# A change to a kernel

A Trainium2 kernel in raw Bass. Each change is traced through the code before it is run; then its result is given, and at the end why.

## The inputs

From the reference program:

~~~python
D_MODEL = 1024
BATCH = 1
SEQ = 256
DEPTH = 2
BRANCH_WIDTH = 512
N_BRANCHES = 3
SWA_Q_HEADS = 8
SWA_KV_HEADS = 2
SWA_GROUP = SWA_Q_HEADS // SWA_KV_HEADS
SWA_HEAD_DIM = BRANCH_WIDTH // SWA_Q_HEADS
WINDOW = 128
N_BUCKETS = 32
MAX_DISTANCE = 128
CONV_CHANNELS = BRANCH_WIDTH
CONV_WIDTH = 31
MLA_HEADS = 8
MLA_Q_RANK = 256
MLA_KV_RANK = 128
MLA_NOPE_DIM = 64
MLA_ROPE_DIM = 32
MLA_V_DIM = BRANCH_WIDTH // MLA_HEADS
ROPE_THETA = 10000.0
Q_BLOCK = 128
D_FF = 4 * D_MODEL
EPS = 1e-6
NEG_INF = -1e30
IN_SPLIT_SIZES = (
    SWA_Q_HEADS * SWA_HEAD_DIM,
    SWA_KV_HEADS * SWA_HEAD_DIM,
    SWA_KV_HEADS * SWA_HEAD_DIM,
    2 * CONV_CHANNELS,
    MLA_Q_RANK,
    MLA_KV_RANK,
    MLA_ROPE_DIM,
    N_BRANCHES * D_MODEL,
)
IN_COLS = sum(IN_SPLIT_SIZES)
IN_SPLIT_POINTS = tuple(sum(IN_SPLIT_SIZES[: i + 1]) for i in range(len(IN_SPLIT_SIZES) - 1))
DEPTH_2 = 1
GRID_W = 64
CTX_LEN = 256
H_RET = 4
RET_DK = 128
RET_DV = 128
RET_W = H_RET * RET_DV
def setup_inputs(seed=0):
    out = dict(first_inputs(seed))
    for name, value in second_inputs(seed + 1).items():
        if name != "x":
            out[name + "_2"] = value
    return out
def setup_inputs(seed=0):
    import zlib
    import numpy as np
    out = dict(_drawn_inputs(seed))
    spreads = {}
    factors = {'swa_sinks': 5.902,
     'g_q_norm': 4.025,
     'g_kv_norm': 3.303,
     'b_conv_ln': 3.579,
     'norm_mix_post_2': 4.203,
     'norm_ffn_post_2': 6.246,
     'gdn_a_log_2': 2.812,
     'ret_gn_w_2': 4.008,
     'gdn_norm_w_2': 4.677}
    for name, (base, spread) in spreads.items():
        noise = np.random.default_rng([zlib.crc32(name.encode()), seed]).standard_normal(out[name].shape)
        drawn = base * np.exp(spread * noise) if base else spread * noise
        out[name] = jnp.asarray(drawn.astype(out[name].dtype))
    for name, factor in factors.items():
        out[name] = (out[name] * factor).astype(out[name].dtype)
    return out
~~~

## The kernel

This version passes the check below. Parts that the changes do not touch are left out, as marked.

~~~python
from contextlib import ExitStack
import numpy as np
import concourse.bass as bass
import concourse.mybir as mybir
ALU = mybir.AluOpType
ACT = mybir.ActivationFunctionType
AX = mybir.AxisListType
F32 = mybir.dt.float32
I32 = mybir.dt.int32
F32R = mybir.dt.float32r
P = 128
D = 1024
T = 256
KT = D // P
LAYERS = 2
# ... lines 16 to 18 left out
CONV_W = 31
N_BUCKETS = 32
FF_TILES = 32
SEG = ((0, 128), (128, 384))
CHUNK = 4096
SLOTS = 4
MOD_CHUNKS = 12
LAYER_CHUNKS = 32
MIX_CHUNKS = 16
# ... lines 28 to 57 left out
def tables():
# ... lines 59 to 66 left out
    half = N_BUCKETS // 2
    thr = [b if b <= half else int(np.ceil(half * (128 / half) ** ((b - half) / half) - 1e-9))
# ... lines 69 to 79 left out
    for n in range(7):
        b = 1 << n
        pair = (i[:, None] // (2 * b)) == (i[None, :] // (2 * b))
        low = pair & ((i[:, None] // b) % 2 == 1) & ((i[None, :] // b) % 2 == 0)
# ... lines 84 to 95 left out
PAIRS = (["x_norm", "q0", "q1", "kv", "cq", "ckv"] + [f"u{i}" for i in range(4)] + ["c_norm"]
         + [f"qup{i}" for i in range(4)] + [f"kup{i}" for i in range(4)] + ["vup0", "vup1"]
         + [f"gate{i}" for i in range(12)][:10] + ["conv_mean", "gate10", "conv_var", "gate11"]
         + [f"branch{i}" for i in range(12)] + [f"out{i}" for i in range(4)] + ["mlp_norm"]
         + [f"up{i}" for i in range(16)] + [f"down{i}" for i in range(4)])
# ... lines 101 to 103 left out
def at(l, per_layer, n):
    return l * per_layer + n
def build(nc, stream, experts, params_once, params_layer, consts, positions, ctx_t, x_t, small, wt_rows, out):
    with ExitStack() as ctx:
        def sb(name, shape, dt=F32):
            return ctx.enter_context(nc.sbuf_tensor(name, shape, dt))
        def sem(name):
            return ctx.enter_context(nc.semaphore(name))
        ps = ctx.enter_context(nc.psum_tensor("ps", [P, 8, 512], F32))
        mem_at = -(-nc.sbuf_base // 32) * 32
        mem = sb("mem", [P, SLOTS * CHUNK + ARENA])
        ring = mem[:, 0:SLOTS * CHUNK].rearrange("p (s n) -> p s n", s=SLOTS)
        arena = mem[:, SLOTS * CHUNK:]
        def placed(name, at_, dims, dt=F32R):
            return nc.alloc_sbuf_tensor_at(name, [P, *dims], dt, offset=mem_at + 4 * at_)
        xT = sb("xT", [P, KT, T])
        cst = sb("cst", [P, CP_FIRST])
        vec = sb("vec", [P, VP_COLS])
        lay_all = sb("lay_all", [P, LAYERS, LP_COLS])
# ... lines 123 to 125 left out
        def carve(at_, *dims):
            n = int(np.prod(dims))
            v = arena[:, at_:at_ + n]
            if len(dims) == 1:
                return v
            names = "abc"[:len(dims)]
# ... lines 132 to 138 stand in the diff
        cqT = carve(9728, 2, T)
        ckvT = carve(10240, 2, T)
        csq = carve(24568, 3, T)
        qcat = carve(10752, HEADS, T)
        kcat = carve(12800, HEADS, T)
        vm = carve(14848, 2, 512)
        yT = carve(15872, 12, T)
        upad = carve(18944, 4, T + CONV_W - 1)
        conv = carve(20088, 4, T)
# ... lines 148 to 157 stand in the diff
        pos_f = carve(0, T + 2)
        dist = relu[:, 0, 0:384]
        reached = probs[:, 0, :]
# ... lines 161 to 163 left out
        half_w = sb("half_w", [P, 4 * CONV_W])
# ... lines 165 to 171 left out
        def L_(name, k):
            return lay[:, LP[name] + k:LP[name] + k + 1]
        s_load = sem("inputs_loaded")
        landed = [sem(f"chunk_landed_{s}") for s in range(SLOTS)]
        used = [sem(f"chunk_used_{s}") for s in range(SLOTS)]
        full = [sem(f"bank_full_{b}") for b in range(2)]
        free = [sem(f"bank_free_{b}") for b in range(2)]
        v_chain = sem("vector_step")
        a_chain = sem("scalar_step")
        s_ones = sem("ones_set")
# ... lines 182 to 188 stand in the diff
        s_sq = sem("squares_ready")
        s_var = sem("variance_ready")
        s_std = sem("deviation_ready")
        s_h = sem("h_ready")
# ... lines 193 to 205 left out
        s_pv = sem("heads_done")
        s_y = sem("y_copied")
        s_cv = sem("conv_done")
# ... lines 209 to 220 stand in the diff
            def __init__(self, eng, s):
                self.eng, self.s, self.n = eng, s, 0
            def __call__(self, ins):
# ... lines 224 to 229 left out
        def bank_of(name):
            return PAIR_AT[name] % 2
        def pair(name):
            return ps[:, bank_of(name), :].rearrange("p (h t) -> p h t", h=2)
        def wait_free(eng, name, l):
            eng.wait_ge(free[bank_of(name)], at(l, BANK_PAIRS, PAIR_AT[name] // 2 + 1))
        def wait_read(eng, name, l):
            eng.wait_ge(free[bank_of(name)], at(l, BANK_PAIRS, PAIR_AT[name] // 2 + 2))
        def wait_full(eng, name, l):
            eng.wait_ge(full[bank_of(name)], at(l, BANK_PAIRS, PAIR_AT[name] // 2 + 1))
        def wait_chunk(pe, l, c):
            pe.wait_ge(landed[c % SLOTS], at(l, 16 * LAYER_CHUNKS // SLOTS, 16 * (MOD_CHUNKS // SLOTS + c // SLOTS + 1)))
        NCHUNK = MOD_CHUNKS + LAYERS * LAYER_CHUNKS + MIX_CHUNKS
# ... lines 243 to 283 left out
        gu_mem = placed("gate_up_weights", 0, [2, CHUNK], F32)
# ... lines 285 to 378 left out
        def bank2(name, *dims):
            v = ps[:, b2(name), :]
# ... lines 381 to 394 left out
        def second_tensor(pe):
            pend = [SLOTS - 1]
            chunk_at = [MOD_CHUNKS + LAYERS * LAYER_CHUNKS]
            ones_m = ones[:, :]
            def mul(o, lhs, rhs, start, stop, **kw):
                mm = nc.tensor.matmul(o, lhs, rhs, start=start, stop=stop, **kw)
                if pend and start and not stop:
                    mm.then_inc(used[pend.pop()], 1)
                return mm
            def take():
                c = chunk_at[0]
                chunk_at[0] += 1
                pe.wait_ge(landed[c % SLOTS], 16 * (c // SLOTS + 1))
                return ring[:, c % SLOTS, :]
            def spent():
                assert not pend
                pend.append((chunk_at[0] - 1) % SLOTS)
            def done(mm, name):
                mm.then_inc(full2[b2(name)], 1)
            def stats(name, src, nk, n, o=0):
                room(pe, name)
                for k in range(nk):
                    mm = mul(bank2(name)[:, o:o + n], ones_m, src(k), k == 0, k == nk - 1)
# ... lines 418 to 424 left out
            stats("norm", lambda k: sq2[:, k, :], KT, 2 * T)
            pe.wait_ge(E_("modulated"), 1)
            for nm in ("rk", "rv"):
                w = take()
                for t in range(4):
                    room(pe, f"{nm}{t}")
                    for k in range(KT):
                        mm = mul(bank2(f"{nm}{t}"), hT[:, k, t * P:(t + 1) * P], w[:, k * 512:(k + 1) * 512], k == 0, k == KT - 1)
                    done(mm, f"{nm}{t}")
                spent()
            for nm in ("gk", "gv"):
                w = take()
                for h in range(4):
                    room(pe, f"{nm}{h}")
                    for k in range(KT):
                        mm = mul(bank2(f"{nm}{h}"), w[:, (h * KT + k) * P:(h * KT + k + 1) * P], hT[:, k, :], k == 0, k == KT - 1)
# ... lines 441 to 443 left out
            for t in range(4):
                for k in range(KT):
                    mm = mul(bank2("gab")[:, 16 * t:16 * t + 16], hT[:, k, t * P:(t + 1) * P], w_small[:, 16 * k:16 * k + 16], k == 0, k == KT - 1)
            done(mm, "gab")
            w = take()
            for t in (2, 3):
                room(pe, f"rq{t}")
                for k in range(KT):
                    mm = mul(bank2(f"rq{t}"), hT[:, k, t * P:(t + 1) * P], w[:, k * 512:(k + 1) * 512], k == 0, k == KT - 1)
                done(mm, f"rq{t}")
            spent()
            def features(names, w, rhs, nk, o=0):
                for i, name in enumerate(names):
                    room(pe, name)
                    for j in range(2):
                        for k in range(nk):
                            a = o + ((2 * i + j) * nk + k) * P
                            mm = mul(bank2(name, 2)[:, j, :], w[:, a:a + P], rhs(k), k == 0, k == nk - 1)
# ... lines 462 to 474 left out
            def turned(name, src):
# ... lines 476 to 627 left out
            def three(o, w_hi, w_lo, x_hi, x_lo, start, stop, **kw):
                nc.tensor.matmul(o, w_hi, x_hi, start=start, stop=False, **kw)
                nc.tensor.matmul(o, w_hi, x_lo, start=False, stop=False, **kw)
                return nc.tensor.matmul(o, w_lo, x_hi, start=False, stop=stop, **kw)
# ... lines 632 to 641 left out
            def down(s, count):
# ... lines 643 to 661 left out
        def second_scalar(act):
# ... lines 663 to 668 left out
            A(sq2[:, :, 0:T], xT[:, :, :], ACT.Square).then_inc(E_("squares"), 1)
# ... lines 670 to 674 left out
            A(sq2[:, :, T:2 * T], xT[:, :, :], ACT.Square).then_inc(E_("squares"), 1)
# ... lines 676 to 713 left out
            for h in range(4):
                act.wait_ge(E_("convs"), h + 1)
                link(A(gkT[:, h, :], gkT[:, h, :], ACT.Silu))
                A(gkt[:, h, :, :].rearrange("p h d -> p (h d)"), gkT[:, h, :], ACT.Square).then_inc(E_("unit_squares"), 1)
# ... lines 718 to 721 left out
            for i in range(2):
                act.wait_ge(E_("convs"), 2 * i + 10)
                link(A(gqT[:, 2 * i:2 * i + 2, :], gqT[:, 2 * i:2 * i + 2, :], ACT.Silu))
                A(gvt[:, i, :, :].rearrange("p (a h) d -> p a (h d)", a=2), gqT[:, 2 * i:2 * i + 2, :], ACT.Square).then_inc(E_("unit_squares"), 1)
# ... lines 726 to 822 left out
            A(gates2[:, 0:8, :], mo, ACT.Square).then_inc(E_("squares"), 1)
# ... lines 824 to 826 left out
            A(gates2[:, 0:8, :], xT[:, :, :], ACT.Square).then_inc(E_("squares"), 1)
# ... lines 828 to 834 left out
            nc.scalar.copy(h2_hi[:, :, :], h2T).then_inc(E_("split_h2"), 1)
# ... lines 836 to 841 left out
            def silu(s, count):
                act.wait_ge(E_(f"gate_up_full_{s}"), count + 2)
                act.wait_ge(E_(f"hidden_{s}"), count + 1)
                A(silu_g[:, s, :, :], ps[:, 2 * s, :].rearrange("p (a t) -> p a t", a=2), ACT.Silu).then_inc(E_(f"silu_{s}"), 1)
            def round_gu(s, count):
                act.wait_ge(E_(f"gate_up_landed_{s}"), (count + 1) * 16)
                for n in range(2):
                    o = slice(2048 * n, 2048 * n + 2048)
                    nc.scalar.copy(gu_hi[:, s, o], gu_mem[:, s, o]).then_inc(E_("gate_up_rounded"), 1)
            def round_dn(s, count):
                act.wait_ge(E_(f"down_landed_{s}"), (count + 1) * 16)
                nc.scalar.copy(dn_hi[:, s, :], dn_mem[:, s, :]).then_inc(E_("down_rounded"), 1)
# ... lines 854 to 864 left out
            A(sq3, ymoe, ACT.Square).then_inc(E_("squares"), 1)
# ... lines 866 to 870 left out
        def sync_tail(sp):
            for s in range(SLOTS):
                sp.wait_ge(used[s], NCHUNK // SLOTS + 1)
            sp.wait_ge(E_("rows_stored"), 16)
            def expert(s, e, count):
                sp.wait_ge(E_(f"gate_up_full_{s}"), count + 1)
                sp.dma_start(gu_mem[:, s, :], experts[bass.ds(e, 1), :, 0:CHUNK].rearrange("a p n -> p (a n)")).then_inc(E_(f"gate_up_landed_{s}"), 16)
                sp.wait_ge(E_(f"hidden_{s}"), count + 1)
                sp.dma_start(wrow[:, s, :], wt_rows[bass.ds(e, 1), :].broadcast_to([P, T])).then_inc(E_(f"row_landed_{s}"), 16)
                sp.wait_ge(E_(f"down_done_{s}"), count + 1)
                sp.dma_start(dn_mem[:, s, :], experts[bass.ds(e, 1), :, CHUNK:].rearrange("a p n -> p (a n)")).then_inc(E_(f"down_landed_{s}"), 16)
# ... lines 882 to 885 left out
            sp.wait_ge(E_("x_out"), 1)
            sp.dma_start(out, xT[:, :, :]).then_inc(s_out, 16)
            sp.wait_ge(s_out, 16)
        def second_vector(dve):
            link = Step(dve, E_("vector_step_2"))
            tt, ts, stt = nc.vector.tensor_tensor, nc.vector.tensor_scalar, nc.vector.scalar_tensor_tensor
# ... lines 892 to 929 left out
            for h in range(8):
                dve.wait_ge(E_("conv_inputs"), h + 1)
                dst = (gkT if h < 4 else gvT)[:, h % 4, :].rearrange("p (q t) -> p q t", q=2)
# ... lines 933 to 992 left out
            for q, s in STEPS[:3]:
                for d in range(2):
# ... lines 995 to 999 left out
                    dst = r_prev[d][d if q == 0 else 1 - d]
# ... lines 1001 to 1202 left out
            tt(h2_lo[:, :, :], h2T, h2_hi[:, :, :].bitcast(F32), ALU.subtract).then_inc(E_("split_h2"), 1)
# ... lines 1204 to 1232 left out
            link(cp(wT_sb[0:64, :], ps[0:64, b2("wT"), 0:T]))
# ... lines 1234 to 1236 left out
            def hidden_of(s, count):
# ... lines 1238 to 1241 left out
                link(tt(h, silu_g[:, s, :, :], ps[:, 2 * s + 1, :].rearrange("p (a t) -> p a t", a=2), ALU.mult))
                link(tt(h, h, wrow[:, s, :].rearrange("p (o t) -> p o t", o=1).broadcast_to([P, 2, T]), ALU.mult))
                link(cp(hid_hi[:, s, :, :], h))
                link(tt(hid_lo[:, s, :, :], h, hid_hi[:, s, :, :].bitcast(F32), ALU.subtract))
                dve.sem_inc(E_(f"hidden_{s}"), 1)
            def rest_gu(s, count):
                for n in range(2):
                    o = slice(2048 * n, 2048 * n + 2048)
                    dve.wait_ge(E_("gate_up_rounded"), count * 4 + 2 * s + n + 1)
                    z = tt(gu_lo[:, s, o], gu_mem[:, s, o], gu_hi[:, s, o].bitcast(F32), ALU.subtract)
                z.then_inc(E_("gate_up_rest"), 1)
            def rest_dn(s, count):
                dve.wait_ge(E_("down_rounded"), count * 2 + s + 1)
                tt(dn_lo[:, s, :], dn_mem[:, s, :], dn_hi[:, s, :].bitcast(F32), ALU.subtract).then_inc(E_("down_rest"), 1)
# ... lines 1256 to 1269 left out
            for b in range(4):
                z = cp(ymoe[:, 2 * b:2 * b + 2, :], ps[:, 4 + b, :].rearrange("p (a t) -> p a t", a=2))
# ... lines 1272 to 1274 left out
            link(ts(stat4, ps[:, 0, 0:T], 1.0 / D, EPS, ALU.mult, ALU.add))
# ... lines 1276 to 1278 left out
            for k in range(KT):
                z = stt(xT[:, k, :], ymoe[:, k, :], gpost2[:, k:k + 1], xT[:, k, :], ALU.mult, ALU.add)
# ... lines 1281 to 1283 left out
        def _(sp):
            sp.dma_start(cst[:, :], consts[:, 0:CP_FIRST]).then_inc(s_load, 16)
            sp.dma_start(vec[:, :], params_once).then_inc(s_load, 16)
            sp.dma_start(pos_i[:, :], positions).then_inc(s_load, 16)
            sp.dma_start(lay_all[:, :, :], params_layer).then_inc(s_load, 16)
            sp.dma_start(xT[:, :, :], x_t).then_inc(s_load, 16)
            with sp.Fori(0, NCHUNK // SLOTS) as i:
                for s in range(SLOTS):
                    sp.wait_ge(used[s], i + 1)
                    sp.dma_start(ring[:, s, :], stream[bass.ds(i * SLOTS + s, 1)].rearrange("a p n -> p (a n)")).then_inc(landed[s], 16)
            for s in range(NCHUNK % SLOTS):
                sp.wait_ge(used[s], NCHUNK // SLOTS + 1)
                sp.dma_start(ring[:, s, :], stream[NCHUNK // SLOTS * SLOTS + s]).then_inc(landed[s], 16)
            sync_tail(sp)
        @block.tensor
        def _(pe):
            ones_m = ones[:, :]
            for s_ in (*used, *free):
                pe.sem_inc(s_, 1)
            pe.wait_ge(s_csil, 1)
            for f in range(48):
                c, o = divmod(f * KT * P, CHUNK)
                if o == 0:
                    pe.wait_ge(landed[c % SLOTS], 16 * (c // SLOTS + 1))
                for k in range(KT):
                    mm = nc.tensor.matmul(ps[:, 7, 2 * f:2 * f + 2], ring[:, c % SLOTS, o + k * P:o + (k + 1) * P],
                                          csil[:, k, :], start=(k == 0), stop=(k == KT - 1))
                if f == 47:
                    mm.then_inc(s_mod, 1)
                elif (o + KT * P) == CHUNK:
                    mm.then_inc(used[c % SLOTS], 1)
            pending = [SLOTS - 1]
            def mul(o, lhs, rhs, start, stop):
                mm = nc.tensor.matmul(o, lhs, rhs, start=start, stop=stop)
                if pending and start and not stop:
                    mm.then_inc(used[pending.pop()], 1)
                return mm
            def spent(chunk):
                assert not pending
                pending.append(chunk % SLOTS)
            pe.wait_ge(s_load, 16 * 5)
            with pe.Fori(0, LAYERS) as l:
                def tiles(name, chunk, offset, lhs_cols, rhs, nk, half, rows=slice(0, P)):
                    for k in range(nk):
                        o = offset + k * lhs_cols
                        mm = mul(pair(name)[rows, half, :], ring[:, chunk % SLOTS, o:o + lhs_cols], rhs(k), k == 0, k == nk - 1)
                    return mm
                def done(mm, name, chunk=None):
                    mm.then_inc(full[bank_of(name)], 1)
                h = lambda k: hx[:, k, :]
                pe.wait_ge(s_sq, at(l, 2, 1))
                wait_free(pe, "x_norm", l)
                for k in range(KT):
                    mm = mul(pair("x_norm")[:, 0, :], ones_m, sq[:, k, :], k == 0, k == KT - 1)
                done(mm, "x_norm")
                pe.wait_ge(s_h, at(l, 2, 1))
                wait_chunk(pe, l, 0)
                for i in range(2):
                    wait_free(pe, f"q{i}", l)
                    for j in range(2):
                        mm = tiles(f"q{i}", 0, (2 * i + j) * 1024, P, h, KT, j)
                    done(mm, f"q{i}")
                spent(0)
                wait_chunk(pe, l, 1)
                wait_free(pe, "kv", l)
                tiles("kv", 1, 0, P, h, KT, 0)
                for t in range(2):
                    for k in range(KT):
                        mm = nc.tensor.matmul(pair("kv")[:, 1, t * P:(t + 1) * P], hx[:, k, t * P:(t + 1) * P],
                                              ring[:, 1, 1024 + k * P:1024 + (k + 1) * P], start=(k == 0), stop=(k == KT - 1))
                done(mm, "kv")
                wait_free(pe, "cq", l)
                tiles("cq", 1, 2048, P, h, KT, 0)
                done(tiles("cq", 1, 3072, P, h, KT, 1), "cq")
                spent(1)
                wait_chunk(pe, l, 2)
                wait_free(pe, "ckv", l)
                tiles("ckv", 2, 0, P, h, KT, 0)
                done(tiles("ckv", 2, 1024, 32, h, KT, 1, slice(64, 96)), "ckv")
                for i in range(4):
# ... lines 1364 to 1367 left out
                    tiles(f"u{i}", c, (i % 2) * 2048, P, h, KT, 0)
                    done(tiles(f"u{i}", c, (i % 2) * 2048 + 1024, P, h, KT, 1), f"u{i}")
# ... lines 1370 to 1373 left out
                for k in range(2):
                    nc.tensor.matmul(pair("c_norm")[:, 0, :], ones_m, csq[:, k, :], start=(k == 0), stop=(k == 1))
                done(nc.tensor.matmul(pair("c_norm")[:, 1, :], ones_m, csq[:, 2, :], start=True, stop=True), "c_norm")
                pe.wait_ge(s_cn, at(l, 1, 1))
                for i in range(4):
                    wait_free(pe, f"qup{i}", l)
                    for j in range(2):
                        mm = tiles(f"qup{i}", 2, 1280 + (2 * i + j) * 192, 96, lambda k: cqT[:, k, :], 2, j, slice(0, 96))
                    done(mm, f"qup{i}")
                for i in range(4):
                    wait_free(pe, f"kup{i}", l)
                    for j in range(2):
                        mm = tiles(f"kup{i}", 2, 2816 + (2 * i + j) * 64, 64, lambda k: ckvT[:, 0, :], 1, j, slice(0, 64))
                    done(mm, f"kup{i}")
                for t in range(2):
                    wait_free(pe, f"vup{t}", l)
                    done(nc.tensor.matmul(ps[:, bank_of(f"vup{t}"), :], ckvT[:, 0, t * P:(t + 1) * P],
                                          ring[:, 2, 3328:3840], start=True, stop=True), f"vup{t}")
                spent(2)
                def scores(n):
                    hd = n % HEADS
                    if n < 8:
                        b = 64 * (hd // 4)
                        q, k = qT[b:b + 64, hd % 4, :], kv[b:b + 64, 0, :]
# ... lines 1398 to 1406 left out
                    for t, (a, e) in enumerate(SEG):
                        mm = nc.tensor.matmul(ps[:, S_BANK + n % 2, a:e], q[:, t * P:(t + 1) * P], k[:, 0:e - a], start=True, stop=True)
                    mm.then_inc(s_sf, 1)
                def turn(n):
# ... lines 1411 to 1413 left out
                    for s in range(3):
                        mm = nc.tensor.transpose(ps[:, T_BANK + n % 2, s * P:(s + 1) * P], probs[:, n % 3, s * P:(s + 1) * P], T_("ident", P))
                    mm.then_inc(s_tf, 1)
                def weigh(n):
# ... lines 1418 to 1422 left out
                    y = ps[b:b + 64, Y_BANK + (n // 2) % 2, 0:T]
# ... lines 1424 to 1430 left out
                def gate_half():
# ... lines 1432 to 1440 left out
                    mm = tiles(name, c, (g % 4) * 1024, P, h, KT, g % 2)
# ... lines 1442 to 1456 left out
                for k in range(4):
                    mm = mul(pair("conv_mean")[:, 0, :], ones_m, conv[:, k, :], k == 0, k == 3)
# ... lines 1459 to 1463 left out
                for k in range(4):
                    mm = mul(pair("conv_var")[:, 0, :], ones_m, upad[:, k, 0:T], k == 0, k == 3)
# ... lines 1466 to 1468 left out
                for b in range(3):
# ... lines 1470 to 1475 left out
                    for i in range(4):
                        name = f"branch{4 * b + i}"
                        wait_free(pe, name, l)
                        for j in range(2):
                            mm = tiles(name, 11 + b, (2 * i + j) * 512, P, lambda k: yT[:, 4 * n + k, :], 4, j)
                        done(mm, name)
                    spent(11 + b)
                pe.wait_ge(s_mg, at(l, 1, 1))
                for i in range(4):
# ... lines 1485 to 1488 left out
                    for j in range(2):
                        mm = tiles(f"out{i}", c, (i % 2 * 2 + j) * 1024, P, lambda k: merged[:, k, :], KT, j)
# ... lines 1491 to 1493 left out
                pe.wait_ge(s_sq, at(l, 2, 2))
                wait_free(pe, "mlp_norm", l)
                for k in range(KT):
# ... lines 1497 to 1509 stand in the diff
                for i in range(4):
                    wait_free(pe, f"down{i}", l)
# ... lines 1512 to 1520 stand in the diff
            second_tensor(pe)
        def gate_conv(act, l):
            act.wait_ge(s_cv, at(l, 1, 1))
            act.wait_ge(s_cl, at(l, 2, 1))
            nc.scalar.activation(upad[:, :, 0:T], conv[:, :, :], ACT.Square).then_inc(s_cc, 1)
        def gate_conv_var(act, l):
            act.wait_ge(s_var, at(l, 4, 3))
            nc.scalar.activation(stat[:, 0, :], stat[:, 0, :], ACT.Sqrt).then_inc(s_std, 1)
            act.wait_ge(s_cl, at(l, 2, 2))
            for k in range(4):
                mm = nc.scalar.activation(yT[:, 4 + k, :], conv[:, k, :], ACT.Silu, bias=L_("b_ln", k), scale=L_("g_ln", k))
            mm.then_inc(s_yc, 1)
        @block.scalar
        def _(act):
# ... lines 1535 to 1543 left out
            with act.Fori(0, LAYERS) as l:
                act.wait_ge(s_ld, at(l, 1, 1))
                nc.scalar.activation(sq[:, :, :], xT[:, :, :], ACT.Square).then_inc(s_sq, 1)
                act.wait_ge(s_var, at(l, 4, 1))
                nc.scalar.activation(stat[:, 0, :], stat[:, 0, :], ACT.Sqrt).then_inc(s_std, 1)
                for i in range(2):
                    wait_full(act, f"q{i}", l)
                    nc.scalar.copy(qT[:, 2 * i:2 * i + 2, :], pair(f"q{i}")).then_inc(free[bank_of(f"q{i}")], 1)
                wait_full(act, "kv", l)
                nc.scalar.copy(kv[:, :, :], pair("kv")).then_inc(free[bank_of("kv")], 1)
# ... lines 1554 to 1557 left out
                nc.scalar.activation(csq[:, 0:2, :], pair("cq"), ACT.Square).then_inc(s_cq, 1)
                nc.scalar.copy(cqT[:, :, :], pair("cq")).then_inc(free[bank_of("cq")], 1)
                wait_full(act, "ckv", l)
                nc.scalar.activation(csq[:, 2, :], pair("ckv")[:, 0, :], ACT.Square).then_inc(s_cq, 1)
                nc.scalar.copy(ckvT[:, 0, :], pair("ckv")[:, 0, :])
                link(nc.scalar.copy(ckvT[64:96, 1, :], pair("ckv")[64:96, 1, :]))
                act.sem_inc(free[bank_of("ckv")], 1)
                act.sem_inc(s_cq, 1)
                for i in range(4):
# ... lines 1567 to 1569 left out
                    nc.scalar.activation(tanh_g[:, i % 2, :], pair(f"u{i}")[:, 1, :], ACT.Tanh, scale=0.5).then_inc(s_tg, 1)
                act.wait_ge(s_var, at(l, 4, 2))
                nc.scalar.activation(stat[:, :, :], stat[:, :, :], ACT.Sqrt).then_inc(s_std, 1)
                for i in range(4):
                    wait_full(act, f"qup{i}", l)
                    link(nc.scalar.copy(qcat[0:96, 2 * i:2 * i + 2, :], pair(f"qup{i}")[0:96]))
                    act.sem_inc(free[bank_of(f"qup{i}")], 1)
                    act.sem_inc(s_up, 1)
                for i in range(4):
                    wait_full(act, f"kup{i}", l)
                    link(nc.scalar.copy(kcat[0:64, 2 * i:2 * i + 2, :], pair(f"kup{i}")[0:64]))
                    act.sem_inc(free[bank_of(f"kup{i}")], 1)
                    act.sem_inc(s_up, 1)
                for t in range(2):
                    wait_full(act, f"vup{t}", l)
                    link(nc.scalar.copy(vm[:, t, :], ps[:, bank_of(f"vup{t}"), :]))
                    act.sem_inc(free[bank_of(f"vup{t}")], 1)
                    act.sem_inc(s_up, 1)
                gate_at = [0]
                def gate_tanh():
# ... lines 1590 to 1592 left out
                    if g == 11:
                        nc.scalar.activation(gates[:, 2 * g:2 * g + 2, :], pair(f"gate{g}"), ACT.Tanh, scale=0.5).then_inc(free[bank_of(f"gate{g}")], 1)
                    else:
                        nc.scalar.activation(gates[:, 2 * g:2 * g + 2, :], pair(f"gate{g}"), ACT.Tanh, scale=0.5).then_inc(free[bank_of(f"gate{g}")], 1)
                def exps(n):
# ... lines 1598 to 1601 left out
                    if n < 8:
                        mm = nc.scalar.activation(nmax[:, n % 3, 2:4], nmax[:, n % 3, 0:2], ACT.Exp, bias=L_("sinks", n))
                    mm.then_inc(s_ex, 1)
                def copy_turned(n):
# ... lines 1606 to 1608 left out
                    nc.scalar.copy(pT[:, n % 2, :], ps[:, T_BANK + n % 2, 0:384]).then_inc(s_pt, 1)
                def copy_y(m):
                    act.wait_ge(s_pv, at(l, 16, 2 * m + 2))
                    y = m if m < 4 else 4 + m
                    nc.scalar.copy(yT[:, y, :], ps[:, Y_BANK + m % 2, 0:T]).then_inc(s_y, 1)
# ... lines 1614 to 1620 left out
                    if i >= 4 and i % 2 == 0:
                        copy_y((i - 4) // 2)
                gate_tanh()
                gate_conv(act, l)
# ... lines 1625 to 1640 stand in the diff
        def _(dve):
            link = Step(dve, v_chain)
            tt, ts, stt = nc.vector.tensor_tensor, nc.vector.tensor_scalar, nc.vector.scalar_tensor_tensor
            nc.vector.memset(ones[:, :], 1.0)
            for k in range(4):
                z = nc.vector.memset(upad[:, k, 0:CONV_W - 1], 0.0)
# ... lines 1647 to 1654 left out
            for t, (a, e) in enumerate(SEG):
                z = ts(dist[:, a:e], pos_f[:, 0:e - a], pos_f[:, T + t:T + t + 1], -1.0, ALU.subtract, ALU.mult)
            rel0 = VP["rel_bias"]
            tt(delta[:, 8:256], vec[:, rel0 + 8:rel0 + 256], vec[:, rel0:rel0 + 248], ALU.subtract)
# ... lines 1659 to 1665 left out
            for n in range(2):
# ... lines 1667 to 1671 left out
                link(stt(R, K, -c1, A, ALU.mult, ALU.add))
                link(stt(R, K, -c2, R, ALU.mult, ALU.add))
                link(stt(R, K, -c3, R, ALU.mult, ALU.add))
# ... lines 1675 to 1684 left out
            with dve.Fori(1, N_BUCKETS) as b:
                link(ts(reached, dist, cst[:, bass.ds(b + CP["thr"], 1)], None, ALU.is_ge))
                for hd in range(HEADS):
                    z = stt(bias[:, hd, :], reached, delta[:, bass.ds(b * HEADS + hd, 1)], bias[:, hd, :], ALU.mult, ALU.add)
# ... lines 1689 to 1692 left out
            for n in range(2):
                z = tt(modT[:, :, n], ps[:, 7, 0:96].rearrange("p (f n) -> p f n", n=2)[:, :, n], b_mod, ALU.add)
            link(z)
# ... lines 1696 to 1702 stand in the diff
                dve.sem_inc(s_ld, 1)
                ts(half_w[:, :], lay[:, LP["w_dw"]:LP["w_dw"] + 4 * CONV_W], 0.5, None, ALU.mult)
                def norm(name, cols, n, dst, g_name, src):
                    wait_full(dve, name, l)
                    link(ts(stat[:, 0, :], pair(name)[:, 0, :], 1.0 / cols, EPS, ALU.mult, ALU.add))
# ... lines 1708 to 1717 stand in the diff
                wait_full(dve, "c_norm", l)
                dve.wait_ge(s_cq, at(l, 3, 3))
                ts(stat[:, 0, :], pair("c_norm")[:, 0, :], 1.0 / 256, EPS, ALU.mult, ALU.add)
                link(ts(stat[:, 1, :], pair("c_norm")[:, 1, :], 1.0 / 128, EPS, ALU.mult, ALU.add))
                dve.sem_inc(free[bank_of("c_norm")], 1)
                nc.vector.reciprocal(stat[:, :, :], stat[:, :, :]).then_inc(s_var, 1)
                dve.wait_ge(s_std, at(l, 4, 2))
                for k in range(2):
                    stt(cqT[:, k, :], cqT[:, k, :], L_("g_q", k), stat[:, 0, :], ALU.mult, ALU.mult)
                stt(ckvT[:, 0, :], ckvT[:, 0, :], L_("g_kv", 0), stat[:, 1, :], ALU.mult, ALU.mult).then_inc(s_cn, 1)
# ... lines 1728 to 1748 left out
                taps = [(k, w) for w in range(CONV_W) for k in range(4)]
                tap_at = [0]
                def conv_steps(n):
                    for k, w in taps[tap_at[0]:tap_at[0] + n]:
                        u = upad[:, k, w:w + T]
                        tap = half_w[:, k * CONV_W + w:k * CONV_W + w + 1]
                        if w == 0:
                            z = ts(conv[:, k, :], u, tap, L_("b_dw", k), ALU.mult, ALU.add)
                        else:
                            z = stt(conv[:, k, :], u, tap, conv[:, k, :], ALU.mult, ALU.add)
# ... lines 1759 to 1761 left out
                def soften(n):
# ... lines 1763 to 1769 left out
                    link(stt(p_, ps[:, S_BANK + n % 2, 0:384], float(scale), m, ALU.mult, ALU.add))
# ... lines 1771 to 1774 left out
                    if n < 8:
                        ts(nmax[:, n % 3, 0:2], nmax[:, n % 3, 0:2], L_("sinks", n), -1.0, ALU.max, ALU.mult).then_inc(s_nm, 1)
# ... lines 1777 to 1796 left out
                link(ts(stat[:, 0, :], pair("conv_mean")[:, 0, :], 1.0 / 512, None, ALU.mult))
                dve.sem_inc(free[bank_of("conv_mean")], 1)
                for k in range(4):
                    z = tt(conv[:, k, :], conv[:, k, :], stat[:, 0, :], ALU.subtract)
                z.then_inc(s_cl, 1)
                wait_full(dve, "conv_var", l)
                link(ts(stat[:, 0, :], pair("conv_var")[:, 0, :], 1.0 / 512, EPS, ALU.mult, ALU.add))
                dve.sem_inc(free[bank_of("conv_var")], 1)
                nc.vector.reciprocal(stat[:, 0, :], stat[:, 0, :]).then_inc(s_var, 1)
                dve.wait_ge(s_std, at(l, 4, 3))
# ... lines 1807 to 1814 stand in the diff
                        name = f"branch{4 * b + i}"
                        wait_full(dve, name, l)
                        if b == 0 and i == 0:
                            wait_read(dve, "gate11", l)
                        g = gates[:, 8 * n + 2 * i:8 * n + 2 * i + 2, :]
                        if b == 0:
                            stt(merged[:, 2 * i:2 * i + 2, :], g, 1.0, pair(name), ALU.add, ALU.mult).then_inc(free[bank_of(name)], 1)
                        else:
                            stt(g, g, 1.0, pair(name), ALU.add, ALU.mult).then_inc(free[bank_of(name)], 1)
# ... lines 1824 to 1845 stand in the diff
                link.restart()
            second_vector(dve)
def _tiles(w, cols):
    k = w.shape[0] // P
    return w[:, cols].reshape(k, P, -1).transpose(1, 0, 2).reshape(P, -1)
def _chunks(parts):
    out, cur, n = [], [], 0
    for a in parts:
        if n + a.shape[1] > CHUNK:
            cur.append(np.zeros((P, CHUNK - n), np.float32))
# ... lines 1856 to 1859 left out
    cur.append(np.zeros((P, CHUNK - n), np.float32))
    out.append(np.concatenate(cur, 1))
    return np.stack(out)
def _features(w, first, count, width=P):
    return [_tiles(w, np.arange(first + i * width, first + (i + 1) * width)) for i in range(count)]
# ... lines 1865 to 1894 left out
def arrays_of(i):
    a = {k: np.asarray(v) for k, v in i.items()}
    stream = [_chunks(_features(a["w_mod_2"][0], 0, 48))]
    for l in range(LAYERS):
        stream.append(_layer_stream(a["w_in"][l], a["w_q_up"][l], a["w_kv_up"][l], a["w_branch"][l], a["w_out"][l],
                                    a["w_up"][l], a["w_down"][l]))
    stream.append(_mix_stream(a["w_in_2"][0], a["w_ret_out_2"][0], a["w_gdn_out_2"][0], a["w_o_2"][0]))
    stream = np.concatenate(stream)
    assert stream.shape[0] == MOD_CHUNKS + LAYERS * LAYER_CHUNKS + MIX_CHUNKS, stream.shape
    gate = np.concatenate([a["w_gate_2"][0], a["w_sh_gate_2"]])
    up = np.concatenate([a["w_up_2"][0], a["w_sh_up_2"]])
    down = np.concatenate([a["w_down_2"][0], a["w_sh_down_2"]])
    n = EXPERTS + 1
    gu = np.stack([gate, up], 1).reshape(n, 2, 8, P, 2, P).transpose(0, 3, 1, 4, 2, 5).reshape(n, P, CHUNK)
# ... lines 1909 to 1948 left out
~~~

## The check

Each version is built for the chip and then run in the instruction-level simulator with its race detector on. The run must end, and the outputs must be finite and agree with the reference within bounds. A version can fail by a data race, a semaphore race, a deadlock, NaN or inf, wrong values, a read of memory that it has not written, or a refusal by the build. The simulator fills memory that was never written with NaN and refuses most reads of bytes that still belong to an earlier tile.

## Change 1, to the kernel above

~~~diff
--- before.py
+++ after.py
@@ -132,7 +132,6 @@
             return v.rearrange(f"p ({' '.join(names)}) -> p {' '.join(names)}", **dict(zip(names, dims)))
         gates = carve(0, 24, T)
         merged = carve(6144, KT, T)
-        hidden = carve(0, FF_TILES, T)
         sq = carve(0, KT, T)
         qT = carve(8192, 4, T)
         kv = carve(9216, 2, T)
@@ -148,10 +147,19 @@
         probs = carve(21112, 3, 384)
         pT = carve(22264, 2, 384)
         tanh_g = carve(23032, 2, T)
-        relu = carve(23544, 2, 512)
+        relu = placed("relu", SLOTS * CHUNK + 22528, [2, 512], F32)
         rot = carve(24568, KT * T // 2)
-        stat = carve(25592, 2, T)
-        hx = carve(26104, KT, T)
+        stat = carve(25600, 2, T)
+        hx = carve(26112, KT, T)
+        ARENA_AT = SLOTS * CHUNK
+        slot_raw = [placed(f"slot_{n}", CHUNK * n, [CHUNK], F32) for n in range(SLOTS)]
+        slot_lo = [placed(f"slot_{n}_rest", CHUNK * n, [CHUNK]) for n in range(SLOTS)]
+        w_hi = placed("weights_rounded", ARENA_AT + 16384, [3, CHUNK // 2])
+        hm_hi = placed("h_mlp_rounded", ARENA_AT + 26112, [KT, T])
+        hm_lo = placed("h_mlp_rest", ARENA_AT + 23552, [KT, T])
+        ff_hi = placed("ff_rounded", ARENA_AT, [FF_TILES, T])
+        ff_lo = placed("ff_rest", ARENA_AT + 8192, [FF_TILES, T])
+        h_mlp = carve(8192, KT, T)
         bias = sb("bias", [P, HEADS, 384])
         rope_cs = sb("rope_cs", [P, 2, T])
         pos_i = sb("pos_i", [P, T + 2], I32)
@@ -182,7 +190,6 @@
         s_csil = sem("csil_ready")
         s_sil = sem("c_exp_ready")
         s_mod = sem("mod_full")
-        s_modT = sem("mod_ready")
         s_ang = sem("angles_reduced")
         s_sin = sem("sin_ready")
         s_ld = sem("layer_start")
@@ -209,12 +216,14 @@
         s_cc = sem("conv_centred")
         s_cl = sem("conv_scaled")
         s_yc = sem("y_conv_ready")
-        s_g = sem("gates_ready")
         s_mg = sem("merged_ready")
         s_xo = sem("x_mixed")
-        s_rl = sem("relu_ready")
         s_hd = sem("hidden_ready")
-        s_hu = sem("relu_spent")
+        s_hh = sem("hidden_rounded")
+        s_hx = sem("h_mlp_ready")
+        s_wh = sem("weights_rounded_ready")
+        s_wl = sem("weights_rest_ready")
+        s_wu = sem("weights_half_used")
         s_end = sem("x_ready")
         s_out = sem("out_stored")
         class Step:
@@ -1497,13 +1506,27 @@
                     mm = mul(pair("mlp_norm")[:, 0, :], ones_m, sq[:, k, :], k == 0, k == KT - 1)
                 done(mm, "mlp_norm")
                 pe.wait_ge(s_h, at(l, 2, 2))
+                def three(o, n, k, lo, x_hi, x_lo, start, stop, first):
+                    pe.wait_ge(s_wl, at(l, 32, n + 1))
+                    hi = w_hi[:, n % 3, k * P:(k + 1) * P]
+                    if first:
+                        mul(o, hi, x_hi, start, False)
+                    else:
+                        nc.tensor.matmul(o, hi, x_hi, start=start, stop=False)
+                    mm = nc.tensor.matmul(o, hi, x_lo, start=False, stop=False)
+                    if first and n:
+                        mm.then_inc(s_wu, 1)
+                    return nc.tensor.matmul(o, lo, x_hi, start=False, stop=stop)
                 for i in range(16):
                     c = 16 + i // 2
                     if i % 2 == 0:
                         wait_chunk(pe, l, c)
                     wait_free(pe, f"up{i}", l)
                     for j in range(2):
-                        mm = tiles(f"up{i}", c, (i % 2 * 2 + j) * 1024, P, h, KT, j)
+                        for k in range(KT):
+                            o = (i % 2 * 2 + j) * 1024 + k * P
+                            mm = three(pair(f"up{i}")[:, j, :], i, j * KT + k, slot_lo[c % SLOTS][:, o:o + P], hm_hi[:, k, :], hm_lo[:, k, :],
+                                       k == 0, k == KT - 1, j == 0 and k == 0)
                     done(mm, f"up{i}")
                     if i % 2 == 1:
                         spent(c)
@@ -1512,9 +1535,11 @@
                     for j in range(2):
                         c = 24 + 2 * i + j
                         wait_chunk(pe, l, c)
-                        if i == 0 and j == 0:
-                            pe.wait_ge(s_hd, at(l, 16, 16))
-                        mm = tiles(f"down{i}", c, 0, P, lambda k: hidden[:, k, :], FF_TILES, j)
+                        for k in range(FF_TILES):
+                            if i == 0 and j == 0 and k % 2 == 0:
+                                pe.wait_ge(s_hd, at(l, 16, k // 2 + 1))
+                            mm = three(pair(f"down{i}")[:, j, :], 16 + 4 * i + 2 * j + k // 16, k % 16, slot_lo[c % SLOTS][:, k * P:(k + 1) * P],
+                                       ff_hi[:, k, :], ff_lo[:, k, :], k == 0, k == FF_TILES - 1, k % 16 == 0)
                         if j == 1:
                             done(mm, f"down{i}")
                         spent(c)
@@ -1625,16 +1650,32 @@
                 gate_tanh()
                 gate_conv_var(act, l)
                 gate_tanh()
+                def round_half(n):
+                    c = 16 + n // 2
+                    wait_chunk(act, l, c)
+                    if n >= 3:
+                        act.wait_ge(s_wu, at(l, 31, n - 2))
+                    nc.scalar.copy(w_hi[:, n % 3, :], ring[:, c % SLOTS, (n % 2) * 2048:(n % 2) * 2048 + 2048]).then_inc(s_wh, 1)
+                act.wait_ge(s_mg, at(l, 1, 1))
+                for n in range(3):
+                    round_half(n)
                 act.wait_ge(s_xo, at(l, 1, 1))
-                act.wait_ge(s_mg, at(l, 1, 1))
                 nc.scalar.activation(sq[:, :, :], xT[:, :, :], ACT.Square).then_inc(s_sq, 1)
                 act.wait_ge(s_var, at(l, 4, 4))
                 nc.scalar.activation(stat[:, 0, :], stat[:, 0, :], ACT.Sqrt).then_inc(s_std, 1)
+                for g in range(4):
+                    act.wait_ge(s_hx, at(l, 4, g + 1))
+                    nc.scalar.copy(hm_hi[:, 2 * g:2 * g + 2, :], h_mlp[:, 2 * g:2 * g + 2, :]).then_inc(s_hh, 1)
                 for i in range(16):
                     wait_full(act, f"up{i}", l)
                     if i >= 2:
                         act.wait_ge(s_hd, at(l, 16, i - 1))
                     nc.scalar.activation(relu[:, i % 2, :], ps[:, bank_of(f"up{i}"), :], ACT.Relu).then_inc(free[bank_of(f"up{i}")], 1)
+                    wait_read(act, f"up{i}", l)
+                    nc.scalar.activation(ff_hi[:, 2 * i:2 * i + 2, :], relu[:, i % 2, :].rearrange("p (h t) -> p h t", h=2), ACT.Square).then_inc(s_hh, 1)
+                    round_half(i + 3)
+                for n in range(19, 32):
+                    round_half(n)
                 link.restart()
             second_scalar(act)
         @block.vector
@@ -1696,7 +1737,6 @@
             for n in (1, 4):
                 z = ts(modT[:, 8 * n:8 * n + 8, :], modT[:, 8 * n:8 * n + 8, :], 1.0, None, ALU.add)
             link(z)
-            dve.sem_inc(s_modT, 1)
             link.restart()
             with dve.Fori(0, LAYERS) as l:
                 link(nc.vector.tensor_copy(lay[:, :], lay_all[:, bass.ds(l, 1), :].rearrange("p a n -> p (a n)")))
@@ -1708,10 +1748,22 @@
                     dve.sem_inc(free[bank_of(name)], 1)
                     nc.vector.reciprocal(stat[:, 0, :], stat[:, 0, :]).then_inc(s_var, 1)
                     dve.wait_ge(s_std, at(l, 4, n))
+                    if n == 4:
+                        for k in range(KT):
+                            z = stt(dst[:, k, :], src[:, k, :], L_(g_name, k), stat[:, 0, :], ALU.mult, ALU.mult)
+                            if k % 2 == 1:
+                                z.then_inc(s_hx, 1)
+                        for g in range(4):
+                            dve.wait_ge(s_hh, at(l, 20, g + 1))
+                            dve.wait_ge(s_hx, at(l, 4, g + 1))
+                            z = tt(hm_lo[:, 2 * g:2 * g + 2, :], dst[:, 2 * g:2 * g + 2, :], hm_hi[:, 2 * g:2 * g + 2, :].bitcast(F32), ALU.subtract)
+                        z.then_inc(s_h, 1)
+                        return
                     for k in range(KT):
                         z = stt(dst[:, k, :], src[:, k, :], L_(g_name, k), stat[:, 0, :], ALU.mult, ALU.mult)
                     z.then_inc(s_h, 1)
                 norm("x_norm", D, 1, hx, "g_mix", xT)
+                nc.vector.memset(upad[:, :, 0:CONV_W - 1], 0.0)
                 for i in range(4):
                     dve.wait_ge(s_tg, at(l, 4, i + 1))
                     stt(upad[:, i, CONV_W - 1:], tanh_g[:, i % 2, :], 1.0, pair(f"u{i}")[:, 0, :], ALU.add, ALU.mult).then_inc(free[bank_of(f"u{i}")], 1)
@@ -1807,8 +1859,6 @@
                 for k in range(4):
                     z = tt(conv[:, k, :], conv[:, k, :], stat[:, 0, :], ALU.mult)
                 z.then_inc(s_cl, 1)
-                dve.wait_ge(s_std, at(l, 4, 3))
-                nc.vector.memset(upad[:, :, 0:CONV_W - 1], 0.0)
                 for b in range(3):
                     n = (0, 2, 1)[b]
                     for i in range(4):
@@ -1824,22 +1874,35 @@
                             wait_read(dve, name, l)
                             z = tt(merged[:, 2 * i:2 * i + 2, :], merged[:, 2 * i:2 * i + 2, :], g, ALU.add)
                 z.then_inc(s_mg, 1)
+                def rest_half(n):
+                    c = 16 + n // 2
+                    dve.wait_ge(s_wh, at(l, 32, n + 1))
+                    o = slice((n % 2) * 2048, (n % 2) * 2048 + 2048)
+                    tt(slot_lo[c % SLOTS][:, o], slot_raw[c % SLOTS][:, o], w_hi[:, n % 3, :].bitcast(F32), ALU.subtract).then_inc(s_wl, 1)
                 for i in range(4):
                     wait_full(dve, f"out{i}", l)
                     xs = xT[:, 2 * i:2 * i + 2, :]
                     stt(xs, pair(f"out{i}"), 0.5, xs, ALU.mult, ALU.add).then_inc(free[bank_of(f"out{i}")], 1)
+                    if i < 3:
+                        rest_half(i)
                 for i in (2, 3):
                     wait_read(dve, f"out{i}", l)
                 dve.sem_inc(s_xo, 1)
-                norm("mlp_norm", D, 4, hx, "g_mlp", xT)
+                norm("mlp_norm", D, 4, h_mlp, "g_mlp", xT)
                 for i in range(16):
-                    wait_read(dve, f"up{i}", l)
+                    dve.wait_ge(s_hh, at(l, 20, 4 + i + 1))
                     r = relu[:, i % 2, :].rearrange("p (h t) -> p h t", h=2)
-                    tt(hidden[:, 2 * i:2 * i + 2, :], r, r, ALU.mult).then_inc(s_hd, 1)
-                for i in range(4):
-                    wait_full(dve, f"down{i}", l)
-                    xs = xT[:, 2 * i:2 * i + 2, :]
-                    tt(xs, xs, pair(f"down{i}"), ALU.add).then_inc(free[bank_of(f"down{i}")], 1)
+                    link(tt(r, r, r, ALU.mult))
+                    tt(ff_lo[:, 2 * i:2 * i + 2, :], r, ff_hi[:, 2 * i:2 * i + 2, :].bitcast(F32), ALU.subtract).then_inc(s_hd, 1)
+                    rest_half(i + 3)
+                for n in range(19, 34):
+                    if n < 32:
+                        rest_half(n)
+                    i = (n - 21) // 4
+                    if n in (21, 25, 29, 33):
+                        wait_full(dve, f"down{i}", l)
+                        xs = xT[:, 2 * i:2 * i + 2, :]
+                        tt(xs, xs, pair(f"down{i}"), ALU.add).then_inc(free[bank_of(f"down{i}")], 1)
                 for i in (2, 3):
                     wait_read(dve, f"down{i}", l)
                 dve.sem_inc(s_end, 1)
~~~

### Trace

**Step 1. The hunks in order.**
- `hidden` is removed.
- `relu` moves from arena word 23544 to 22528 as a placed F32 tensor. `stat` moves to 25600 and `hx` to 26112.
- New placed views appear: `slot_raw`/`slot_lo` over the four ring slots, `w_hi`, `hm_hi`, `hm_lo`, `ff_hi`, `ff_lo`, and a carved `h_mlp`.
- `s_modT`, `s_g`, `s_rl`, `s_hu` go. `s_hh`, `s_hx`, `s_wh`, `s_wl`, `s_wu` come.
- PE: `up` and `down` become three products per weight tile, with waits on `s_wl` and increments of `s_wu`.
- ACT: `round_half`, the `hm_hi` copies, the `ff_hi` squares, and an earlier `s_mg` wait.
- DVE: `norm` gains an `n == 4` branch, the `upad` memset moves to the top of a layer, and `rest_half`, `ff_lo` and the interleaved down adds appear.

**Step 2. Do the arena ranges collide while live?**
In words: `ff_hi` 0–8192, `ff_lo` 8192–16384, `w_hi` 16384–22528, `relu` 22528–23552, `hm_lo` 23552–25600, `stat` 25600–26112, `hm_hi` 26112–28160. These abut and none overlap. `h_mlp` 8192–10240 lies under `ff_lo`. `rot` ends at 25592, below `stat`. The upper end grows by 8 words, from 28152 to 28160. The value of `ARENA` is left out, so its bound is not decided here.

**Step 3. Is anything old still read under `w_hi`?**
It covers the tail of `yT`, `upad`, `conv`, `probs` and the first part of `pT`. ACT first writes it after `act.wait_ge(s_mg, at(l, 1, 1))`. `s_mg` comes from the last DVE add, after `wait_full` on the last branch pair, so the PE has finished reading `yT`. The `conv_var` matmuls on `upad` precede DVE's `conv_var` wait. `conv` is last read by ACT's own Silu, whose `s_yc` feeds the branches. The attention reads of `probs` and `pT` precede the heads in `yT`. Closed by the `s_mg` wait.

**Step 4. Is the padding of `upad` zero again?**
`w_hi` ruins it each layer. The new `memset(upad[:, :, 0:CONV_W - 1], 0.0)` runs after `norm("x_norm"...)` in the next layer, by which time DVE has waited for every `down` pair and PE is done with `w_hi`. Does the convolution read it too early on the same engine? The Trainium skill says the DVE drain does not make a same-engine read-after-write safe. Between them stands `link(ts(stat[:, 1, :], pair("c_norm")...))` and the later `s_std` wait, which follows a DVE increment and ACT's reply. The VectorE queue is strict FIFO per the skill, so that round trip lies behind the memset. The removed `s_std` wait has its twin just before the kept `conv` multiply, so nothing else loses it.

**Step 5. `relu`, `hm_lo`, `hm_hi`, `h_mlp`.**
`relu` lies over `pT` and `tanh_g`; ACT writes it at `up0`, after attention and after DVE consumed `tanh_g`. `dist` moves with it to 22528–22912, which only `pT` shares among printed views, and `pT` is first written in the layers. The lines defining `delta` are left out. `hm_lo` lies over `csq` and `rot`, both long spent. `hm_hi` equals the `hx` range; the gate matmuls finished before `s_mg`, and ACT writes only after `s_hx`. `h_mlp` covers `qT`, `kv`, `cqT`, spent likewise.

**Step 6. The norm handshake.**
DVE writes `h_mlp` pairs and increments `s_hx` four times; ACT copies group g after `s_hx` g+1 and increments `s_hh`. DVE subtracts after both waits, and the last subtract gives `s_h`. Thus `s_h` stays at two per layer and PE's `at(l, 2, 2)` covers both parts. `ff_lo` pair 0 overwrites `h_mlp` only after `s_hh` 5, beyond ACT's four copies; DVE's own reads precede it. No gap here.

**Step 7. Counts per layer.**
`s_wh`: 3 + 16 + 13 = 32. `s_wl`: rest 0–2, 3–18, 19–31 = 32. `s_wu`: halves 1–31 = 31, matching `at(l, 31, n - 2)`. `s_hh`: 4 + 16 = 20. `s_hd`: 16. `s_hx`: 4. Every stride agrees.

**Step 8. Does the triple buffer hold?**
`round_half(n)` refills slot n%3, last used by half n−3. It waits `s_wu` ≥ n−2, raised by the second matmul of half n−2. Matmuls complete in program order, so half n−3 is fully read. DVE's read of that slot preceded PE's `s_wl` wait. For n = 3: `s_wu` 1, from half 1, so half 0 is spent. For n = 31: 29. Next layer's rounds 0–2 come after `s_ld`, behind all `down` adds.

**Step 9. Indices.**
`up5`: chunk 18, `o = (2+j)*1024 + k*128`, and `w_hi` column `(8j+k)*128` is the second half less 2048. They agree. `down3`, j = 1, k = 31: n = 16+12+2+1 = 31, chunk 31, column 31·128, `w_hi` column 15·128. Agree.

**Step 10. Ring slots.**
`mul` pops `pending` only on a start; at k = 16 of `down` start is false, and k = 0 already popped. Each `spent` meets an empty list, and the last leaves slot 3, as at the start of the loop. `used` follows PE's reads; ACT's rounding and DVE's in-place rest precede them through `s_wh` and `s_wl`, so the refill is ordered. DVE reads DMA bytes behind ACT's `wait_chunk`. `tt` in place has equal addresses and two inputs, so no second-port split applies.

**Step 11. Can the engines wait in a ring?**
ACT at rounds 0–2 wants chunks 16 and 17, which need chunks 12 and 13 released; chunk 13 goes at `out0`, which follows `s_mg`. DVE's rest 2 comes after `out2`, with chunk 17 already freed. At `up0` ACT waits `s_wu` 1, hence `up1`, needing `s_wl` 2: already given. At `up7`, round 10 waits `s_wu` 8, `up8`, needing rest 8 from DVE's trip 5 and the bank of `up6`: both earlier. At `up15`, round 18 waits 16, `down0`, needing rest 16 from trip 13 and the bank of `up14`. Later, `down0` needs rests 16–19, and DVE waits for it at n = 21. Rest 26 needs `s_wu` 24, `down2`, needing `down0`'s bank, freed at 21. Rest 30 needs half 28, `down3`, whose bank is freed at 25. The last add is at 33, after rest 31. No ring.

**Step 12. `relu` and the `ff` parts.**
ACT writes `relu`, waits on its own release by `wait_read`, squares into `ff_hi`, increments `s_hh`. DVE then squares in place, with `link` before the subtract, and increments `s_hd`. ACT reuses the half at i after `s_hd` i−1. PE's `down` waits `s_hd` k//2+1 for each pair. `ff_hi` covers `sq` and `merged`, both read before `up0`.

**Step 13. Legality and values.**
All matmul operands of the triples are F32R, written by ACT copies, squares or DVE subtracts into F32R, and read back by `bitcast(F32)`. The second part's `three` uses the same split. Each group is one start and one stop over its 256 columns, and the two halves of a bank run one after the other. hi·hi + hi·lo + lo·hi drops only lo·lo. ACT's square may differ from DVE's, but `ff_lo` takes up the difference.

**Step 14. Weighing.**
No printed line gives a failure. The unseen `ARENA` bound and setup views remain small risks. The riskiest new access is DVE's in-place rest in a ring slot that DMA refills; PE's `s_wl` wait before the `used` increment closes it. The forecast is that the run ends with matching values.

Verdict before the run: it passes the check (chance of passing: 84 in 100).

### Result

The version read memory that it had not written, or went out of bounds.

~~~text
RuntimeError: Attempt to read data for sbuf tensor slot_0_50 (id: 15) accessed memory that's potentially conflicting with
  - mem (line 109, 
~~~

## Trying a fix

The message names a read through `slot_0`, the F32 tensor that `slot_raw` places over ring slot 0, of bytes which potentially conflict with `mem`; it is cut after `mem (line 109,`. The ring DMA writes those bytes through `ring`, a view of `mem`. ACT's `round_half(0)` reads chunk 16 through `ring` too, which is allowed. DVE's `rest_half(0)` then reads the same chunk as `slot_raw[0]`. Nothing was ever written through that tensor, so the bytes still belong to `mem`, and no semaphore changes that. The `slot_raw` operand of the change set this off. A repair must read the raw weights under the name that wrote them. `ring` does so without redirecting the shared DMA. All four slots share the slip; the one edited operand serves them all. `slot_lo`, `w_hi`, `hm_hi`, `hm_lo`, `ff_hi`, `ff_lo` and `relu` are written through themselves before their printed reads.

~~~diff
--- before.py
+++ after.py
@@ -153,5 +153,4 @@
         hx = carve(26112, KT, T)
         ARENA_AT = SLOTS * CHUNK
-        slot_raw = [placed(f"slot_{n}", CHUNK * n, [CHUNK], F32) for n in range(SLOTS)]
         slot_lo = [placed(f"slot_{n}_rest", CHUNK * n, [CHUNK]) for n in range(SLOTS)]
         w_hi = placed("weights_rounded", ARENA_AT + 16384, [3, CHUNK // 2])
@@ -1879,5 +1878,5 @@
                     dve.wait_ge(s_wh, at(l, 32, n + 1))
                     o = slice((n % 2) * 2048, (n % 2) * 2048 + 2048)
-                    tt(slot_lo[c % SLOTS][:, o], slot_raw[c % SLOTS][:, o], w_hi[:, n % 3, :].bitcast(F32), ALU.subtract).then_inc(s_wl, 1)
+                    tt(slot_lo[c % SLOTS][:, o], ring[:, c % SLOTS, o], w_hi[:, n % 3, :].bitcast(F32), ALU.subtract).then_inc(s_wl, 1)
                 for i in range(4):
                     wait_full(dve, f"out{i}", l)
~~~

The subtract now reads each half as `mem`, which the DMA wrote, and writes it as `slot_lo`, which PE reads. ACT reads the other half through `ring` while its bytes are still untouched, and the next DMA rewrites the whole slot before another `ring` read. Addresses, counts and waits stay as they were. The remaining risks are ownership kept more coarsely than by bytes, and a fault in left-out setup views near the moved `relu`, hidden until now. Chance of passing: 77 in 100.

The patched version passed the check.

The run confirms that the refusal goes away once `rest_half` reads through `ring`, and that outputs agree; it was not run on a chip, and the removal of the `slot_raw` line was not tested alone. The patch only quiets the check: the same bytes are read under the same waits. It gives up no overlap and no part of the change except the unused handles.

## Why change 1 failed

The check states the rule: most reads of bytes that still belong to an earlier tile are refused. Before the change every printed ring slot access of the two layers, the DMA's included, went through `ring`, so writer and reader shared one handle.

By the code only the checker objects. The order is `landed`, then ACT's `wait_chunk`, then `s_wh`, then the DVE read, and the full 16 means the data has landed. This takes `mem` to start at `mem_at`, as the placement intends; not run on a chip.

The trace in hindsight. Step 10 went wrong: "DVE reads DMA bytes behind ACT's `wait_chunk`." It settled the order and the addresses, and never asked under which name the bytes were written, although the check's own wording says most such reads are refused. Step 5 compared ranges and lifetimes only.

Step 14 repeated the slip by naming the in-place rest as the riskiest access and closing it with `s_wl`, a semaphore, although the risk was ownership. Its sentence "No printed line gives a failure" is also false: the printed placement of `slot_raw`, the DMA through `ring` and the read in `rest_half` give the refusal together.

Step 11 also slips in words: after `out2` it is chunk 13 that has been freed; chunk 17 then lands in that slot. Its conclusion of no deadlock agrees with the patched version, which ran to the end.

To carry over. When a change places a new tensor over bytes of an existing one, check for each read which handle last wrote those bytes, the DMA's included. A semaphore that orders the two accesses does not meet this checker's ownership rule.
